# A change to a kernel

A Trainium2 kernel in Tile. Each change is traced through the code before it is run; then its result is given, and at the end why.

## The inputs

From the reference program:

~~~python
D_MODEL = 4096
BATCH = 1
SEQ = 256
DEPTH = 1
CHUNK = 64
GMLP_BLOCK = 128
GMLP_WIDTH = D_MODEL // 2
GMLP_GROUP_DIM = 128
GMLP_GROUPS = GMLP_WIDTH // GMLP_GROUP_DIM
DN_WIDTH = D_MODEL // 2
DN_HEAD_DIM = 128
DN_HEADS = DN_WIDTH // DN_HEAD_DIM
CONV_WIDTH = 4
NORM_EPS = 1e-6
IN_SIZES = (GMLP_WIDTH, GMLP_WIDTH, GMLP_WIDTH, 3 * DN_WIDTH, DN_WIDTH, DN_HEADS, DN_HEADS, D_MODEL, D_MODEL)
N_IN_COLS = 3 * GMLP_WIDTH + 4 * DN_WIDTH + 2 * DN_HEADS + 2 * D_MODEL
kernel_name = "hybrid_gmlp_gated_deltanet_trunk"
_first_inputs = setup_inputs
_narrow_inputs = setup_inputs
~~~

The reference program's inputs, by name, type and shape:

~~~text
x: float32 [1, 256, 4096]
norm_g: float32 [1, 4096]
w_in: float32 [1, 4096, 22560]
conv_w: float32 [1, 4, 6144]
a_log: float32 [1, 16]
dt_bias: float32 [1, 16]
dn_norm_g: float32 [1, 128]
ln_g: float32 [1, 2048]
ln_b: float32 [1, 2048]
w_s: float32 [1, 16, 128, 128]
b_s: float32 [1, 16, 128]
w_br_gmlp: float32 [1, 2048, 4096]
w_br_dn: float32 [1, 2048, 4096]
w_out: float32 [1, 4096, 4096]
final_g: float32 [4096]
~~~

## The kernel

This version passes the check below.

~~~python
from contextlib import ExitStack
import numpy as np
import concourse.bass as bass
import concourse.tile as tile
from concourse import mybir
from concourse._compat import with_exitstack
F32 = mybir.dt.float32
F32R = mybir.dt.float32r
AF = mybir.ActivationFunctionType
ALU = mybir.AluOpType
AX = mybir.AxisListType
PSUM = bass.MemoryType.PSUM
DRAM = bass.MemoryType.DRAM
P = 128
S = 256
D = 4096
KT = D // P
W = D // 2
NC = 512
EPS = 1e-6
U0, V0, ZG0, Q0, K0, VV0, ZD0, BA0, GG0, GD0 = (
    0, 2048, 4096, 6144, 8192, 10240, 12288, 14336, 14368, 18464)
KPD = 2
LEAD = 2
BLK = 64
TAIL = 4
class Job:
    def __init__(self, w, col, nk, src, done, before=None):
        self.w, self.col, self.nk, self.src = w, col, nk, src
        self.done, self.before = done, before
@with_exitstack
def trunk(ctx, tc, t):
    nc = tc.nc
    V, A, T, G = nc.vector, nc.scalar, nc.tensor, nc.gpsimd
    cst = ctx.enter_context(tc.tile_pool(name="cst", bufs=1))
    xtp = ctx.enter_context(tc.tile_pool(name="xtp", bufs=1))
    wp = ctx.enter_context(tc.tile_pool(name="wp", bufs=3))
    dr = ctx.enter_context(tc.tile_pool(name="dr", bufs=1, space=DRAM))
    pm = ctx.enter_context(tc.tile_pool(name="pm", bufs=6, space=PSUM))
    ps = ctx.enter_context(tc.tile_pool(name="ps", bufs=2, space=PSUM))
    def bank():
        return ps.tile([P, 512], F32, name="side")
    ng = cst.tile([P, KT], F32, name="ng")
    xs = [xtp.tile([P, 2, 4, S], F32R, name=f"xs{k}") for k in range(KT // 4)]
    ident = cst.tile([P, P], F32, name="ident")
    upr = cst.tile([P, P], F32, name="upr")
    low = cst.tile([P, P], F32, name="low")
    lowr = cst.tile([P, P], F32R, name="lowr")
    ones = cst.tile([P, P], F32, name="ones")
    half = cst.tile([P, 8], F32, name="half")
    rstd = cst.tile([P, 2], F32, name="rstd")
    dng = cst.tile([P, P], F32, name="dng")
    alog = cst.tile([P, 16], F32, name="alog")
    dtb = cst.tile([P, 16], F32, name="dtb")
    beta = cst.tile([P, 2, 16], F32, name="beta")
    gl = cst.tile([P, 2, 16], F32, name="gl")
    glh = cst.tile([P, 2, 16], F32R, name="glh")
    gll = cst.tile([P, 2, 16], F32R, name="gll")
    gam = cst.tile([P, 16], F32, name="gam")
    kdec = cst.tile([P, 16], F32, name="kdec")
    ygs = [dr.tile([P, 4, S], F32, name=f"ygs{c}") for c in range(4)]
    yds = [dr.tile([P, 4, S], F32, name=f"yds{c}") for c in range(4)]
    pres = {(q, g): dr.tile([S + 3, NC], F32, name=f"pre{q}{g}") for q in "kqv" for g in range(4)}
    sgs = [dr.tile([P, 2, NC], F32, name=f"sgs{c}") for c in range(16)]
    V.memset(ones, 1.0)
    V.memset(half, -0.5)
    def rs(out, in_, n):
        G.tensor_tensor(out=out, in0=in_, in1=half[:, 0:n], op=ALU.pow)
    lanes = [[], []]
    wait = [0, 0]
    def step():
        for i, q in enumerate(lanes):
            if wait[i] > 0:
                wait[i] -= 1
                continue
            while q:
                try:
                    n = next(q[0])
                    wait[i] = (n or 1) - 1
                    break
                except StopIteration:
                    q.pop(0)
    def drain(only=None):
        while any(q for i, q in enumerate(lanes) if only is None or i in only):
            step()
    def done_by(what):
        if lanes[0] or lanes[1]:
            print("unfinished before", what, [[g.__name__ for g in q] for q in lanes])
        drain()
    def heads(b):
        return b.rearrange("p (h e) -> p h e", h=4)
    pend = []
    def fetch(job, k, apart=False):
        raw = wp.tile([P, KPD, NC], F32, name="raw", bufs=5)
        src = job.w[k * P:(k + KPD) * P, job.col:job.col + NC].rearrange("(k p) c -> p k c", p=P)
        if apart:
            for kk in range(KPD):
                nc.sync.dma_start(out=raw[:, kk], in_=src[:, kk])
        else:
            nc.sync.dma_start(out=raw, in_=src)
        return raw
    def split0(raw):
        h = wp.tile([P, KPD, NC], F32R, name="wh")
        l = wp.tile([P, KPD, NC], F32R, name="wl")
        r = xraw.pop(0)
        for kk in range(KPD):
            A.copy(h[:, kk], raw[:, kk])
            V.tensor_tensor(out=l[:, kk], in0=raw[:, kk], in1=h[:, kk].bitcast(F32), op=ALU.subtract)
            split_xk(r, kk, kk)
        return h, l
    def split(raw, end=False):
        pool, tag = (pd, "e") if end else (wp, "")
        h = pool.tile([P, KPD, NC], F32R, name="wh" + tag, bufs=TAIL if end else 3)
        l = pool.tile([P, KPD, NC], F32R, name="wl" + tag, bufs=TAIL if end else 3)
        A.copy(h, raw)
        V.tensor_tensor(out=l, in0=raw, in1=h.bitcast(F32), op=ALU.subtract)
        return h, l
    def mms(job, k, h, l, acc, ms=(0, 1)):
        for kk in range(KPD):
            a, r = job.src(k + kk)
            f, e = k + kk == 0, k + kk == job.nk - 1
            for m in ms:
                xh = a[:, 0, r, m * P:(m + 1) * P]
                xl = a[:, 1, r, m * P:(m + 1) * P]
                T.matmul(acc[m], lhsT=xh, rhs=h[:, kk], start=f, stop=False)
                T.matmul(acc[m], lhsT=xh, rhs=l[:, kk], start=False, stop=False)
                T.matmul(acc[m], lhsT=xl, rhs=h[:, kk], start=False, stop=e)
    def stream():
        units = [(j, k) for j in jobs for k in range(0, j.nk, KPD)]
        raws, sp, acc, late = {}, {}, None, []
        for i in range(len(units) + LEAD):
            if i < len(units):
                j, k = units[i]
                if k == 0 and j.before:
                    j.before()
            if i == 0:
                for n in range(4):
                    raws[n] = fetch(*units[n], n == 0)
                    first_x(n)
            elif i + 3 < len(units):
                first_x(i + 3)
                raws[i + 3] = fetch(*units[i + 3])
            if i < len(units):
                if i == 0:
                    sp[i] = split0(raws.pop(i))
                else:
                    split_x(i)
                    sp[i] = split(raws.pop(i), i >= len(units) - TAIL)
            n = i - LEAD
            if n >= 0:
                j, k = units[n]
                if k == 0:
                    acc = [pm.tile([P, 512], F32, name="acc") for _ in range(2)]
                u = sp.pop(n)
                if n < len(units) - TAIL:
                    mms(j, k, *u, acc)
                    if k + KPD == j.nk:
                        j.done(acc)
                    step()
                else:
                    drain()
                    mms(j, k, *u, acc, (0,))
                    late.append((k, u))
        j.done(acc, 0)
        for k, u in late:
            mms(j, k, *u, acc, (1,))
        j.done(acc, 1)
    phb = ExitStack()
    pb = phb.enter_context(tc.tile_pool(name="pb", bufs=1))
    xraw = {}
    def first_x(i):
        if i < KT // KPD:
            xraw[i] = pb.tile([P, KPD, S], F32, name="xraw", bufs=4)
            src = t["xT"][i * KPD * P:(i + 1) * KPD * P, :].rearrange("(k p) s -> p k s", p=P)
            if i == 0:
                nc.scalar.dma_start(out=xraw[i][:, 0], in_=src[:, 0])
                nc.scalar.dma_start(out=ng, in_=t["norm_g"])
                nc.scalar.dma_start(out=xraw[i][:, 1], in_=src[:, 1])
            else:
                (nc.scalar if i < 4 else nc.sync).dma_start(out=xraw[i], in_=src)
    def split_x(i):
        if i < KT // KPD:
            r = xraw.pop(i)
            for kk in range(KPD):
                split_xk(r, kk, i * KPD + kk)
    def split_xk(r, kk, k):
        g = ng[:, k:k + 1]
        h, l = xs[k // 4][:, 0, k % 4], xs[k // 4][:, 1, k % 4]
        A.activation(h, r[:, kk], AF.Copy, scale=g)
        V.scalar_tensor_tensor(out=l, in0=r[:, kk], scalar=g, in1=h.bitcast(F32),
                               op0=ALU.mult, op1=ALU.subtract)
    lng = pb.tile([P, W], F32, name="lng")
    lnb = pb.tile([P, W], F32, name="lnb")
    wst = pb.tile([P, 16, P], F32, name="wst")
    bs = pb.tile([P, 16], F32, name="bs")
    vg = [pb.tile([P, W], F32, name=f"vg{m}") for m in range(2)]
    vsum = pb.tile([P, 8], F32, name="vsum")
    st = pb.tile([P, 16], F32, name="st")
    def norm_gen():
        yield 10
        G.dma_start(out=ident, in_=t["ident"])
        G.dma_start(out=upr, in_=t["upr"])
        G.dma_start(out=low, in_=t["low"])
        G.dma_start(out=dng, in_=t["dn_norm_g"].partition_broadcast(P))
        G.dma_start(out=alog, in_=t["a_log"].partition_broadcast(P))
        G.dma_start(out=dtb, in_=t["dt_bias"].partition_broadcast(P))
        yield 4
        V.tensor_copy(lowr, low)
        zz = pb.tile([3, NC], F32, name="zz")
        G.memset(zz, 0.0)
        yield 2
        for p in pres.values():
            G.dma_start(out=p[0:3], in_=zz)
        for m in range(2):
            for c in range(8):
                xt = pb.tile([P, NC], F32, name="xt", bufs=3)
                nc.sync.dma_start(out=xt, in_=t["x"][m * P:(m + 1) * P, c * NC:(c + 1) * NC])
                yield
                A.activation(xt, xt, AF.Square, accum_out=st[:, m * 8 + c:m * 8 + c + 1])
        yield
        ss = cst.tile([P, 2], F32, name="ss")
        V.tensor_reduce(out=ss, in_=st.rearrange("p (m c) -> p m c", m=2), axis=AX.X, op=ALU.add)
        V.tensor_scalar(out=ss, in0=ss, scalar1=1.0 / D, scalar2=EPS, op0=ALU.mult, op1=ALU.add)
        rs(rstd, ss, 2)
        yield
        G.dma_start(out=lng, in_=t["ln_g"].partition_broadcast(P))
        G.dma_start(out=lnb, in_=t["ln_b"].partition_broadcast(P))
        G.dma_start(out=wst, in_=t["w_sT"])
        G.dma_start(out=bs, in_=t["b_sT"])
        G.memset(wst[64:P, :, 0:64], 0.0)
        yield
    lanes[0].append(norm_gen())
    def done_v(c):
        def f(acc):
            def gen():
                for m in range(2):
                    A.activation(vg[m][:, c * NC:(c + 1) * NC], acc[m], AF.Gelu,
                                 scale=rstd[:, m:m + 1], accum_out=vsum[:, m * 4 + c:m * 4 + c + 1])
                yield
                if c == 3:
                    yield from ln_gen()
            lanes[0].append(gen())
        return f
    def ln_gen():
        mu = pb.tile([P, 2], F32, name="mu")
        s2 = pb.tile([P, 8], F32, name="s2")
        V.tensor_reduce(out=mu, in_=vsum.rearrange("p (m c) -> p m c", m=2), axis=AX.X, op=ALU.add)
        V.tensor_scalar(out=mu, in0=mu, scalar1=1.0 / W, scalar2=None, op0=ALU.mult)
        for m in range(2):
            for c in range(4):
                v = vg[m][:, c * NC:(c + 1) * NC]
                V.tensor_scalar(out=v, in0=v, scalar1=mu[:, m:m + 1], scalar2=None, op0=ALU.subtract)
                j = pb.tile([P, NC], F32, name="xt", bufs=3)
                A.activation(j, v, AF.Square, accum_out=s2[:, m * 4 + c:m * 4 + c + 1])
                yield
        r = pb.tile([P, 2], F32, name="r")
        V.tensor_reduce(out=r, in_=s2.rearrange("p (m c) -> p m c", m=2), axis=AX.X, op=ALU.add)
        V.tensor_scalar(out=r, in0=r, scalar1=1.0 / W, scalar2=EPS, op0=ALU.mult, op1=ALU.add)
        r2 = pb.tile([P, 2], F32, name="r2")
        rs(r2, r, 2)
        yield 2
        for c in range(4):
            for m in range(2):
                v = vg[m][:, c * NC:(c + 1) * NC]
                V.scalar_tensor_tensor(out=v, in0=v, scalar=r2[:, m:m + 1],
                                       in1=lng[:, c * NC:(c + 1) * NC], op0=ALU.mult, op1=ALU.mult)
                V.tensor_tensor(out=v, in0=v, in1=lnb[:, c * NC:(c + 1) * NC], op=ALU.add)
                yield
    gu = {}
    def done_u(c):
        def f(acc):
            u = pb.tile([P, 2, NC], F32, name="gu", bufs=2)
            gu[c] = u
            def gen():
                for m in range(2):
                    A.activation(u[:, m], acc[m], AF.Gelu, scale=rstd[:, m:m + 1])
                yield
            lanes[0].append(gen())
        return f
    def done_z(c):
        def f(acc):
            z = pb.tile([P, 2, NC], F32, name="zt", bufs=2)
            def gen():
                for m in range(2):
                    A.activation(z[:, m], acc[m], AF.Silu, scale=rstd[:, m:m + 1])
                yield
                u = gu.pop(c)
                for m in range(2):
                    V.tensor_tensor(out=z[:, m], in0=z[:, m], in1=u[:, m], op=ALU.mult)
                    b = bank()
                    for i in range(4):
                        g = c * 4 + i
                        T.matmul(b[:, i * P:(i + 1) * P], lhsT=wst[:, g], rhs=vg[m][:, g * P:(g + 1) * P],
                                 start=True, stop=True)
                    yield
                    for i in range(4):
                        g = c * 4 + i
                        o = z[:, m, i * P:(i + 1) * P]
                        V.scalar_tensor_tensor(out=o, in0=b[:, i * P:(i + 1) * P], scalar=bs[:, g:g + 1],
                                               in1=o, op0=ALU.add, op1=ALU.mult)
                    yield
                for m in range(2):
                    b = bank()
                    for i in range(4):
                        T.transpose(out=b[:, i * P:(i + 1) * P], in_=z[:, m, i * P:(i + 1) * P], identity=ident)
                    yield
                    y = pb.tile([P, 4, P], F32, name="yt", bufs=2)
                    A.copy(y, heads(b))
                    yield
                    nc.sync.dma_start(out=ygs[c][:, :, m * P:(m + 1) * P], in_=y)
            lanes[0].append(gen())
        return f
    def ba_gen():
        w = pb.tile([P, KT, 32], F32, name="baw")
        nc.sync.dma_start(out=w, in_=t["w_in"][:, BA0:BA0 + 32].rearrange("(k p) c -> p k c", p=P))
        yield 6
        hl = pb.tile([P, KT + 1, 2, 32], F32R, name="bahl")
        V.memset(hl[:, KT].bitcast(F32), 0.0)
        A.copy(hl[:, 0:KT, 0], w)
        yield
        V.tensor_tensor(out=hl[:, 0:KT, 1], in0=w, in1=hl[:, 0:KT, 0].bitcast(F32), op=ALU.subtract)
        yield 2
        b = bank()
        for k in range(KT):
            T.matmul(b, lhsT=hl[:, k:k + 2].rearrange("p k e c -> p (k e c)"), rhs=xs[k // 4][:, :, k % 4],
                     start=k == 0, stop=k == KT - 1)
            if k % 4 == 3:
                yield
        bt = pb.tile([BLK, 2, S], F32, name="bt")
        A.copy(bt, b[0:BLK].rearrange("p (e s) -> p e s", e=2))
        yield 2
        b = bank()
        for m in range(2):
            T.transpose(out=b[:, m * P:m * P + BLK], in_=bt[:, 0, m * P:(m + 1) * P], identity=ident[0:BLK, 0:BLK])
            T.transpose(out=b[:, m * P + BLK:(m + 1) * P], in_=bt[:, 1, m * P:(m + 1) * P],
                        identity=ident[0:BLK, 0:BLK])
        yield
        bv = b[:, 0:S].rearrange("p (m c) -> p m c", m=2)
        ba = pb.tile([P, 2, 32], F32, name="ba")
        A.copy(ba, bv[:, :, 32:64])
        V.tensor_tensor(out=ba, in0=ba, in1=bv[:, :, 64:96], op=ALU.add)
        V.tensor_tensor(out=ba, in0=ba, in1=bv[:, :, 0:32], op=ALU.add)
        z = pb.tile([P, 2, 16], F32, name="z")
        for m in range(2):
            A.activation(beta[:, m], ba[:, m, 0:16], AF.Sigmoid, scale=rstd[:, m:m + 1])
            V.scalar_tensor_tensor(out=z[:, m], in0=ba[:, m, 16:32], scalar=rstd[:, m:m + 1],
                                   in1=dtb, op0=ALU.mult, op1=ALU.add)
        yield
        zp = pb.tile([P, 2, 16], F32, name="zp")
        V.tensor_scalar(out=zp, in0=z, scalar1=0.0, scalar2=None, op0=ALU.max)
        u = pb.tile([P, 2, 16], F32, name="u")
        V.scalar_tensor_tensor(out=u, in0=zp, scalar=-2.0, in1=z, op0=ALU.mult, op1=ALU.add)
        A.activation(u, u, AF.Exp)
        ea = pb.tile([P, 16], F32, name="ea")
        A.activation(ea, alog, AF.Exp)
        yield
        q = pb.tile([P, 2, 16], F32, name="q")
        V.tensor_scalar(out=q, in0=u, scalar1=2.0, scalar2=None, op0=ALU.add)
        V.reciprocal(q, q)
        V.tensor_tensor(out=q, in0=q, in1=u, op=ALU.mult)
        q2 = pb.tile([P, 2, 16], F32, name="q2")
        V.tensor_tensor(out=q2, in0=q, in1=q, op=ALU.mult)
        p = pb.tile([P, 2, 16], F32, name="p")
        V.tensor_scalar(out=p, in0=q2, scalar1=1.0 / 19, scalar2=1.0 / 17, op0=ALU.mult, op1=ALU.add)
        for n in (15, 13, 11, 9, 7, 5, 3, 1):
            V.tensor_tensor(out=p, in0=p, in1=q2, op=ALU.mult)
            V.tensor_scalar(out=p, in0=p, scalar1=1.0 / n, scalar2=None, op0=ALU.add)
        V.tensor_tensor(out=p, in0=p, in1=q, op=ALU.mult)
        V.scalar_tensor_tensor(out=p, in0=p, scalar=2.0, in1=zp, op0=ALU.mult, op1=ALU.add)
        for m in range(2):
            V.scalar_tensor_tensor(out=gl[:, m], in0=p[:, m], scalar=-1.0, in1=ea, op0=ALU.mult, op1=ALU.mult)
        yield
        V.tensor_copy(glh, gl)
        V.tensor_tensor(out=gll, in0=gl, in1=glh.bitcast(F32), op=ALU.subtract)
        b = bank()
        T.matmul(b[:, 0:16], lhsT=upr, rhs=gl[:, 1], start=True, stop=True)
        T.matmul(b[:, 16:32], lhsT=low, rhs=gl[:, 0], start=True, stop=True)
        A.activation(gam, b[:, 0:16], AF.Exp)
        A.activation(kdec, b[:, 16:32], AF.Exp)
        yield
    pha = ExitStack()
    pa = None
    def open_a():
        nonlocal pa
        done_by("b")
        phb.close()
        pa = pha.enter_context(tc.tile_pool(name="pa", bufs=1))
    kTs, qTs, ktk, vtk, zgs = {}, {}, {}, {}, {}
    def tok4():
        return pa.tile([P, 2, NC], F32, name="tok4", bufs=4)
    def tmp2():
        return pa.tile([P, 4, P], F32, name="tmp2", bufs=4)
    def bc(a):
        return a.unsqueeze(2).broadcast_to([P, 4, P])
    def done_conv(kind, g):
        c0 = {"q": 0, "k": W, "v": 2 * W}[kind] + g * NC
        pre = pres[kind, g]
        def f(acc):
            def gen():
                x = (tok4() if kind == "q" else
                     pa.tile([P, 2, NC], F32, name=kind + "tok", bufs=2 if kind == "v" else 1))
                for m in range(2):
                    A.activation(x[:, m], acc[m], AF.Copy, scale=rstd[:, m:m + 1])
                yield
                nc.sync.dma_start(out=pre[3:].rearrange("(m p) c -> p m c", m=2), in_=x)
                yield
                for i in (3, 0, 1, 2):
                    cw = pa.tile([P, NC], F32, name="cw", bufs=2)
                    nc.sync.dma_start(out=cw, in_=t["conv_w"][i, c0:c0 + NC].partition_broadcast(P))
                    if i < 3:
                        h = tok4()
                        nc.sync.dma_start(out=h, in_=pre[i:i + S].rearrange("(m p) c -> p m c", m=2))
                    yield 2
                    for m in range(2):
                        if i == 3:
                            V.tensor_tensor(out=x[:, m], in0=x[:, m], in1=cw, op=ALU.mult)
                        else:
                            V.tensor_tensor(out=h[:, m], in0=h[:, m], in1=cw, op=ALU.mult)
                            V.tensor_tensor(out=x[:, m], in0=x[:, m], in1=h[:, m], op=ALU.add)
                yield
                A.activation(x, x, AF.Silu)
                if kind == "v":
                    vtk[g] = x
                    return
                ss = pa.tile([P, 2, 4], F32, name="ss" + kind)
                for m in range(2):
                    sq = tmp2()
                    A.activation(sq, heads(x[:, m]), AF.Square)
                    V.tensor_reduce(out=ss[:, m], in_=sq, axis=AX.X, op=ALU.add)
                yield
                sf = ss.rearrange("p m h -> p (m h)")
                V.tensor_scalar(out=sf, in0=sf, scalar1=EPS, scalar2=None, op0=ALU.add)
                r = pa.tile([P, 2, 4], F32, name="r" + kind)
                rf = r.rearrange("p m h -> p (m h)")
                rs(rf, sf, 8)
                if kind == "q":
                    G.tensor_scalar(out=rf, in0=rf, scalar1=float(P) ** -0.5, scalar2=None, op0=ALU.mult)
                yield 2
                xT = pa.tile([P, 4, S], F32, name=kind + "T")
                for m in range(2):
                    V.tensor_tensor(out=heads(x[:, m]), in0=heads(x[:, m]), in1=bc(r[:, m]), op=ALU.mult)
                    yield
                    b = bank()
                    for h in range(4):
                        T.transpose(out=b[:, h * P:(h + 1) * P], in_=x[:, m, h * P:(h + 1) * P], identity=ident)
                    yield
                    A.copy(xT[:, :, m * P:(m + 1) * P], heads(b))
                if kind == "k":
                    ktk[g], kTs[g] = x, xT
                else:
                    qTs[g] = xT
                    lanes[1].append(dn_gen(g))
                yield
            lanes[0].append(gen())
        return f
    def done_zd(g):
        def f(acc):
            z = pa.tile([P, 2, 4, P], F32, name="zg")
            zgs[g] = z
            def gen():
                for m in range(2):
                    A.activation(z[:, m], acc[m].rearrange("p (h e) -> p h e", h=4), AF.Silu,
                                 scale=rstd[:, m:m + 1])
                yield
                V.tensor_tensor(out=z.rearrange("p m h e -> p (m h) e"), in0=z.rearrange("p m h e -> p (m h) e"),
                                in1=dng.unsqueeze(1).broadcast_to([P, 8, P]), op=ALU.mult)
                yield
            lanes[0].append(gen())
        return f
    def dn_gen(g):
        kT, qT, kt, vt = kTs.pop(g), qTs.pop(g), ktk.pop(g), vtk.pop(g)
        h0 = g * 4
        bp = beta[:, :, h0:h0 + 4]
        nts, ats = [], []
        nscr = dr.tile([16, BLK, BLK], F32, name="nscr", bufs=2)
        for m in range(2):
            gh = pa.tile([P, 4, P], F32R, name="gh")
            gw = pa.tile([P, 4, P], F32R, name="gw")
            for dst, src in ((gh, glh), (gw, gll)):
                V.tensor_tensor(out=dst, in0=upr.unsqueeze(1).broadcast_to([P, 4, P]),
                                in1=bc(src.bitcast(F32)[:, m, h0:h0 + 4]), op=ALU.mult)
            yield 2
            b = bank()
            T.matmul(b, lhsT=lowr, rhs=gh.rearrange("p h e -> p (h e)"), start=True, stop=False)
            T.matmul(b, lhsT=lowr, rhs=gw.rearrange("p h e -> p (h e)"), start=False, stop=True)
            dt = tmp2()
            A.activation(dt, heads(b), AF.Exp)
            V.tensor_tensor(out=dt, in0=dt, in1=upr.unsqueeze(1).broadcast_to([P, 4, P]), op=ALU.mult)
            yield
            nt = pa.tile([P, 4, P], F32, name=f"nt{m}")
            at = pa.tile([P, 4, P], F32, name=f"at{m}")
            ms = slice(m * P, (m + 1) * P)
            for q in range(2):
                b = bank()
                for i in range(2):
                    h = q * 2 + i
                    T.matmul(b[:, i * S:i * S + P], lhsT=kT[:, h, ms], rhs=kT[:, h, ms], start=True, stop=True)
                    T.matmul(b[:, i * S + P:i * S + S], lhsT=kT[:, h, ms], rhs=qT[:, h, ms], start=True, stop=True)
                yield
                bv = b.rearrange("p (i c e) -> p i c e", i=2, c=2)
                for i in range(2):
                    h = q * 2 + i
                    V.scalar_tensor_tensor(out=nt[:, h], in0=bv[:, i, 0], scalar=bp[:, m, h:h + 1],
                                           in1=dt[:, h], op0=ALU.mult, op1=ALU.mult)
                V.tensor_tensor(out=at[:, q * 2:q * 2 + 2], in0=bv[:, :, 1], in1=dt[:, q * 2:q * 2 + 2], op=ALU.mult)
                yield
            nts.append(nt)
            ats.append(at)
        yield
        for m in range(2):
            for i in range(2):
                nc.sync.dma_start(
                    out=nscr.rearrange("(m i h) a b -> m i a h b", m=2, i=2)[m, i],
                    in_=nts[m][i * BLK:(i + 1) * BLK, :, i * BLK:(i + 1) * BLK])
        nl = pa.tile([P, BLK, BLK], F32, name="big")
        xs = pa.tile([P, 8, BLK], F32, name="xs")
        tm = pa.tile([P, 8, BLK], F32, name="tm")
        nc.sync.dma_start(out=xs, in_=t["delta"])
        yield 3
        for c in range(8):
            nc.sync.dma_start(out=nl[c * 16:(c + 1) * 16], in_=nscr)
            if c % 2:
                yield
        yield 4
        done = 0.0
        for j in range(BLK - 1):
            n = BLK - 1 - j
            tv = tm[:, :, 0:n]
            V.tensor_tensor(out=tv, in0=xs[:, :, j:j + 1].broadcast_to([P, 8, n]),
                            in1=nl[:, j, j + 1:].unsqueeze(1).broadcast_to([P, 8, n]), op=ALU.mult)
            V.tensor_tensor(out=xs[:, :, j + 1:], in0=xs[:, :, j + 1:], in1=tv, op=ALU.subtract)
            done += 2 * (8 * n / 0.96 + 70)
            if done > (700 if lanes[0] else 1100):
                done = 0.0
                yield
        xscr = dr.tile([16, BLK, BLK], F32, name="xscr", bufs=2)
        big = pa.tile([P, 8, 4, P], F32, name="big")
        xts, os, w, st_ = [big[:, 0], big[:, 1]], [big[:, 2], big[:, 3]], big[:, 4], big[:, 5]
        G.memset(big[:, 0:2], 0.0)
        yield 2
        for c in range(8):
            nc.sync.dma_start(out=xscr[:, c * 8:(c + 1) * 8], in_=xs[c * 16:(c + 1) * 16])
            if c % 2:
                yield
        yield 3
        for m in range(2):
            for i in range(2):
                nc.sync.dma_start(
                    out=xts[m][i * BLK:(i + 1) * BLK, :, i * BLK:(i + 1) * BLK],
                    in_=xscr.rearrange("(m i h) a b -> m i a h b", m=2, i=2)[m, i])
            yield
        yield 4
        for m in range(2):
            v, xt, nt, at, o = heads(vt[:, m]), xts[m], nts[m], ats[m], os[m]
            ms = slice(m * P, (m + 1) * P)
            if m == 1:
                b = bank()
                for h in range(4):
                    T.matmul(b[:, h * P:(h + 1) * P], lhsT=kT[:, h, ms], rhs=st_[:, h], start=True, stop=True)
                ks = tmp2()
                V.tensor_tensor(out=ks, in0=heads(b), in1=bc(gam[:, h0:h0 + 4]), op=ALU.mult)
                V.tensor_tensor(out=v, in0=v, in1=ks, op=ALU.subtract)
                yield 2
            b = bank()
            for h in range(4):
                T.matmul(b[:, h * P:(h + 1) * P], lhsT=xt[:, h], rhs=v[:, h], start=True, stop=True)
            y0 = tmp2()
            A.copy(y0[0:BLK], heads(b)[0:BLK])
            yield 2
            b = bank()
            for h in range(4):
                T.matmul(b[:, h * P:(h + 1) * P], lhsT=nt[0:BLK, h], rhs=y0[0:BLK, h], start=True, stop=True)
            V.tensor_tensor(out=v[BLK:P], in0=v[BLK:P], in1=heads(b)[BLK:P], op=ALU.subtract)
            yield 2
            b = bank()
            for h in range(4):
                T.matmul(b[:, h * P:(h + 1) * P], lhsT=xt[:, h], rhs=v[:, h], start=True, stop=True)
            V.tensor_tensor(out=w, in0=heads(b), in1=bc(bp[:, m]), op=ALU.mult)
            if m == 0:
                wk = tmp2()
                V.tensor_tensor(out=wk, in0=w, in1=bc(kdec[:, h0:h0 + 4]), op=ALU.mult)
            yield 2
            b = bank()
            for h in range(4):
                T.matmul(b[:, h * P:(h + 1) * P], lhsT=at[:, h], rhs=w[:, h], start=True, stop=True)
            if m == 0:
                A.copy(o, heads(b))
                yield
                b = bank()
                for h in range(4):
                    T.matmul(b[:, h * P:(h + 1) * P], lhsT=kt[:, 0, h * P:(h + 1) * P], rhs=wk[:, h], start=True, stop=True)
                A.copy(st_, heads(b))
                yield 2
            else:
                b2 = bank()
                for h in range(4):
                    T.matmul(b2[:, h * P:(h + 1) * P], lhsT=qT[:, h, ms], rhs=st_[:, h], start=True, stop=True)
                V.tensor_tensor(out=o, in0=heads(b2), in1=bc(gam[:, h0:h0 + 4]), op=ALU.mult)
                V.tensor_tensor(out=o, in0=o, in1=heads(b), op=ALU.add)
                yield 2
        s2 = pa.tile([P, 2, 4], F32, name="s2")
        for m in range(2):
            sq = tmp2()
            A.activation(sq, os[m], AF.Square)
            V.tensor_reduce(out=s2[:, m], in_=sq, axis=AX.X, op=ALU.add)
            yield
        V.tensor_scalar(out=s2, in0=s2, scalar1=1.0 / P, scalar2=EPS, op0=ALU.mult, op1=ALU.add)
        r = pa.tile([P, 2, 4], F32, name="r8")
        rs(r.rearrange("p m h -> p (m h)"), s2.rearrange("p m h -> p (m h)"), 8)
        yield
        zg = zgs.pop(g)
        for m in range(2):
            o = os[m]
            V.tensor_tensor(out=o, in0=o, in1=bc(r[:, m]), op=ALU.mult)
            V.tensor_tensor(out=o, in0=o, in1=zg[:, m], op=ALU.mult)
            yield
        for m in range(2):
            b = bank()
            for h in range(4):
                T.transpose(out=b[:, h * P:(h + 1) * P], in_=os[m][:, h], identity=ident)
            y = tmp2()
            A.copy(y, heads(b))
            yield 2
            nc.sync.dma_start(out=yds[g][:, :, m * P:(m + 1) * P], in_=y)
    def done_gate(i):
        def f(acc):
            z = (pc.tile([P, 2, NC], F32, name="sg", bufs=4) if pc else
                 tok4())
            def gen():
                for m in range(2):
                    A.activation(z[:, m], acc[m], AF.Sigmoid, scale=rstd[:, m:m + 1])
                yield
                nc.sync.dma_start(out=sgs[i], in_=z)
            lanes[0].append(gen())
        return f
    phc = ExitStack()
    pc = None
    ys = {}
    def open_c():
        nonlocal pc
        done_by("a")
        pha.close()
        pc = phc.enter_context(tc.tile_pool(name="pc", bufs=1))
        def gen():
            for i in range(8):
                yr = pc.tile([P, 4, S], F32, name="yr", bufs=1)
                nc.sync.dma_start(out=yr, in_=(ygs + yds)[i])
                ys[i] = pc.tile([P, 2, 4, S], F32R, name=f"ys{i}")
                yield 2
                A.copy(ys[i][:, 0], yr)
                yield
                V.tensor_tensor(out=ys[i][:, 1], in0=yr, in1=ys[i][:, 0].bitcast(F32), op=ALU.subtract)
                yield
        lanes[1].append(gen())
    sig, part = {}, {}
    def before_br(i):
        def f():
            sig[i] = pc.tile([P, 2, NC], F32, name="sg", bufs=4)
            nc.sync.dma_start(out=sig[i], in_=sgs[i])
        return f
    def done_br(i):
        d, second = i // 2, i % 2
        def f(acc):
            s = sig.pop(i)
            def gen():
                for m in range(2):
                    V.tensor_tensor(out=s[:, m], in0=acc[m], in1=s[:, m], op=ALU.mult)
                if not second:
                    part[d] = s
                    yield
                    return
                q = part.pop(d)
                for m in range(2):
                    V.tensor_tensor(out=s[:, m], in0=s[:, m], in1=q[:, m], op=ALU.add)
                yield
                for m in range(2):
                    b = bank()
                    for c in range(4):
                        T.transpose(out=b[:, c * P:(c + 1) * P], in_=s[:, m, c * P:(c + 1) * P], identity=ident)
                    ms = slice(m * P, (m + 1) * P)
                    A.copy(xs[d][:, 0, :, ms], heads(b))
                    V.tensor_tensor(out=xs[d][:, 1, :, ms], in0=heads(b), in1=xs[d][:, 0, :, ms].bitcast(F32),
                                    op=ALU.subtract)
                    yield
            lanes[0].append(gen())
        return f
    phd = ExitStack()
    pd = None
    fin = {}
    def open_d():
        nonlocal pd
        done_by("c")
        phc.close()
        pd = phd.enter_context(tc.tile_pool(name="pd", bufs=1))
        fin["o"] = [pd.tile([P, D], F32, name=f"fo{m}") for m in range(2)]
        fin["s"] = pd.tile([P, 16], F32, name="fs")
    xin = {}
    def before_out(c):
        def f():
            if c == 0:
                open_d()
            xin[c] = [pd.tile([P, NC], F32, name="xin", bufs=4) for _ in range(2)]
            for m in range(2):
                nc.sync.dma_start(out=xin[c][m], in_=t["x"][m * P:(m + 1) * P, c * NC:(c + 1) * NC])
            fin[c] = pd.tile([P, NC], F32, name="fg", bufs=2)
            nc.sync.dma_start(out=fin[c], in_=t["final_g"][c * NC:(c + 1) * NC].partition_broadcast(P))
        return f
    def done_out(c):
        cs = slice(c * NC, (c + 1) * NC)
        def one(acc, m):
            x = xin[c][m]
            V.tensor_tensor(out=x, in0=acc[m], in1=x, op=ALU.add)
            j = pd.tile([P, NC], F32, name="junk", bufs=2)
            A.activation(j, x, AF.Square, accum_out=fin["s"][:, m * 8 + c:m * 8 + c + 1])
            V.tensor_tensor(out=fin["o"][m][:, cs], in0=x, in1=fin[c], op=ALU.mult)
        def f(acc, only=None):
            if only is not None:
                one(acc, only)
                store(only)
                return
            def gen():
                for m in range(2):
                    one(acc, m)
                yield
            lanes[0].append(gen())
        return f
    def store(m):
        ss = pd.tile([P, 1], F32, name="ssf", bufs=2)
        V.tensor_reduce(out=ss, in_=fin["s"][:, m * 8:(m + 1) * 8], axis=AX.X, op=ALU.add)
        V.tensor_scalar(out=ss, in0=ss, scalar1=1.0 / D, scalar2=EPS, op0=ALU.mult, op1=ALU.add)
        r = pd.tile([P, 1], F32, name="rf", bufs=2)
        rs(r, ss, 1)
        for c in range(8):
            cs = slice(c * NC, (c + 1) * NC)
            o = fin["o"][m][:, cs]
            if c % 3 != 2:
                V.tensor_scalar(out=o, in0=o, scalar1=r, scalar2=None, op0=ALU.mult)
            else:
                A.activation(o, o, AF.Copy, scale=r)
            nc.sync.dma_start(out=t["out"][m * P:(m + 1) * P, cs], in_=o)
    def xsrc(k):
        return xs[k // 4], k % 4
    win = t["w_in"]
    jobs = []
    for c in range(4):
        jobs.append(Job(win, V0 + c * NC, KT, xsrc, done_v(c)))
    for c in range(4):
        jobs.append(Job(win, U0 + c * NC, KT, xsrc, done_u(c)))
        jobs.append(Job(win, ZG0 + c * NC, KT, xsrc, done_z(c)))
    for g in range(4):
        jobs.append(Job(win, VV0 + g * NC, KT, xsrc, done_conv("v", g)))
        jobs.append(Job(win, K0 + g * NC, KT, xsrc, done_conv("k", g)))
        jobs.append(Job(win, Q0 + g * NC, KT, xsrc, done_conv("q", g)))
        jobs.append(Job(win, ZD0 + g * NC, KT, xsrc, done_zd(g)))
        for i in range(g * 3, 16 if g == 3 else g * 3 + 3):
            d, second = i // 2, i % 2
            jobs.append(Job(win, (GD0 if second else GG0) + d * NC, KT, xsrc, done_gate(i),
                            open_c if i == 14 else None))
    for i in range(16):
        d, second = i // 2, i % 2
        jobs.append(Job(t["w_br_dn"] if second else t["w_br_gmlp"], d * NC, KT // 2,
                        (lambda k, s=second * 4: (ys[s + k // 4], k % 4)), done_br(i), before_br(i)))
    for c in range(8):
        jobs.append(Job(t["w_out"], c * NC, KT, xsrc, done_out(c), before_out(c)))
    def start_ba(acc, f=jobs[10].done):
        f(acc)
        lanes[1].append(ba_gen())
    jobs[10].done = start_ba
    def first_a(acc, f=jobs[12].done):
        open_a()
        f(acc)
    jobs[12].done = first_a
    stream()
    phd.close()
_SHAPES = {
    "xT": (D, S), "x": (S, D), "norm_g": (P, KT), "w_in": (D, 22560), "conv_w": (4, 3 * W),
    "a_log": (16,), "dt_bias": (16,), "dn_norm_g": (P,), "ln_g": (W,), "ln_b": (W,),
    "w_sT": (P, 16, P), "b_sT": (P, 16), "w_br_gmlp": (W, D), "w_br_dn": (W, D), "w_out": (D, D),
    "final_g": (D,), "ident": (P, P), "upr": (P, P), "low": (P, P), "delta": (P, 8, BLK),
}
def build():
    import concourse.bacc as bacc
    nc = bacc.Bacc("TRN2", target_bir_lowering=False, num_devices=1)
    aps = {n: nc.dram_tensor(n, s, F32, kind="ExternalInput").ap() for n, s in _SHAPES.items()}
    aps["out"] = nc.dram_tensor("out", (S, D), F32, kind="ExternalOutput").ap()
    with tile.TileContext(nc) as tc:
        trunk(tc, aps)
    return nc
def lay_out(i):
    c = np.ascontiguousarray
    f = {n: np.asarray(v) for n, v in i.items()}
    x = f["x"][0]
    ij = np.arange(P)
    lane = np.arange(P) // 16
    delta = np.zeros((P, 8, BLK), np.float32)
    for q in range(8):
        delta[ij, q, lane * 8 + q] = 1.0
    return {
        "xT": c(x.T), "x": c(x), "norm_g": c(f["norm_g"][0].reshape(KT, P).T), "w_in": c(f["w_in"][0]),
        "conv_w": c(f["conv_w"][0]),
        "a_log": c(f["a_log"][0]), "dt_bias": c(f["dt_bias"][0]), "dn_norm_g": c(f["dn_norm_g"][0]),
        "ln_g": c(f["ln_g"][0]), "ln_b": c(f["ln_b"][0]),
        "w_sT": c(f["w_s"][0].transpose(2, 0, 1)), "b_sT": c(f["b_s"][0].T),
        "w_br_gmlp": c(f["w_br_gmlp"][0]), "w_br_dn": c(f["w_br_dn"][0]), "w_out": c(f["w_out"][0]),
        "final_g": c(f["final_g"]),
        "ident": np.eye(P, dtype=np.float32),
        "upr": (ij[:, None] <= ij[None, :]).astype(np.float32),
        "low": (ij[:, None] > ij[None, :]).astype(np.float32),
        "delta": delta,
    }
def kernel(**inputs):
    from concourse.bass_utils import run_bass_kernel_spmd
    nc = build()
    res = run_bass_kernel_spmd(nc, [lay_out(inputs)], core_ids=[0])
    return np.asarray(res.results[0]["out"]).reshape(1, S, D)
~~~

## The check

Each version is built for the chip and then run in the instruction-level simulator with its race detector on. The run must end, and the outputs must be finite and agree with the reference within bounds. A version can fail by a data race, a semaphore race, a deadlock, NaN or inf, wrong values, a read of memory that it has not written, or a refusal by the build. The simulator fills memory that was never written with NaN and refuses most reads of bytes that still belong to an earlier tile. Tile gives a tile its slot at its first write; tiles of one tag take their slots in the order in which the code first writes them, while other ready work may be reordered; a deadlock over slots is found when the kernel is built.

## Change 1, to the kernel above

~~~diff
--- before.py
+++ after.py
@@ -41,6 +41,9 @@
     def bank():
         return ps.tile([P, 512], F32, name="side")
     ng = cst.tile([P, KT], F32, name="ng")
+    warm = cst.tile([P, 1], F32, name="warm")
+    V.memset(warm, 0.0)
+    A.copy(warm, warm)
     xs = [xtp.tile([P, 2, 4, S], F32R, name=f"xs{k}") for k in range(KT // 4)]
     ident = cst.tile([P, P], F32, name="ident")
     upr = cst.tile([P, P], F32, name="upr")
@@ -175,9 +178,9 @@
             if i == 0:
                 nc.scalar.dma_start(out=xraw[i][:, 0], in_=src[:, 0])
                 nc.scalar.dma_start(out=ng, in_=t["norm_g"])
-                nc.scalar.dma_start(out=xraw[i][:, 1], in_=src[:, 1])
+                nc.sync.dma_start(out=xraw[i][:, 1], in_=src[:, 1])
             else:
-                (nc.scalar if i < 4 else nc.sync).dma_start(out=xraw[i], in_=src)
+                nc.sync.dma_start(out=xraw[i], in_=src)
     def split_x(i):
         if i < KT // KPD:
             r = xraw.pop(i)
@@ -197,20 +200,8 @@
     vsum = pb.tile([P, 8], F32, name="vsum")
     st = pb.tile([P, 16], F32, name="st")
     def norm_gen():
-        yield 10
-        G.dma_start(out=ident, in_=t["ident"])
-        G.dma_start(out=upr, in_=t["upr"])
-        G.dma_start(out=low, in_=t["low"])
-        G.dma_start(out=dng, in_=t["dn_norm_g"].partition_broadcast(P))
-        G.dma_start(out=alog, in_=t["a_log"].partition_broadcast(P))
-        G.dma_start(out=dtb, in_=t["dt_bias"].partition_broadcast(P))
-        yield 4
-        V.tensor_copy(lowr, low)
-        zz = pb.tile([3, NC], F32, name="zz")
-        G.memset(zz, 0.0)
-        yield 2
-        for p in pres.values():
-            G.dma_start(out=p[0:3], in_=zz)
+        yield 16
+        nc.sync.dma_start(out=ident, in_=t["ident"])
         for m in range(2):
             for c in range(8):
                 xt = pb.tile([P, NC], F32, name="xt", bufs=3)
@@ -223,13 +214,29 @@
         V.tensor_scalar(out=ss, in0=ss, scalar1=1.0 / D, scalar2=EPS, op0=ALU.mult, op1=ALU.add)
         rs(rstd, ss, 2)
         yield
-        G.dma_start(out=lng, in_=t["ln_g"].partition_broadcast(P))
-        G.dma_start(out=lnb, in_=t["ln_b"].partition_broadcast(P))
-        G.dma_start(out=wst, in_=t["w_sT"])
-        G.dma_start(out=bs, in_=t["b_sT"])
+        nc.sync.dma_start(out=lng, in_=t["ln_g"].partition_broadcast(P))
+        yield 2
+        nc.sync.dma_start(out=lnb, in_=t["ln_b"].partition_broadcast(P))
+        yield 2
+        nc.sync.dma_start(out=wst, in_=t["w_sT"])
+        yield 2
         G.memset(wst[64:P, :, 0:64], 0.0)
-        yield
-    lanes[0].append(norm_gen())
+        nc.sync.dma_start(out=bs, in_=t["b_sT"])
+        nc.sync.dma_start(out=dng, in_=t["dn_norm_g"].partition_broadcast(P))
+        yield 2
+        nc.sync.dma_start(out=alog, in_=t["a_log"].partition_broadcast(P))
+        nc.sync.dma_start(out=dtb, in_=t["dt_bias"].partition_broadcast(P))
+        yield 2
+        nc.sync.dma_start(out=upr, in_=t["upr"])
+        nc.sync.dma_start(out=low, in_=t["low"])
+        zz = pb.tile([3, NC], F32, name="zz")
+        G.memset(zz, 0.0)
+        yield 4
+        V.tensor_copy(lowr, low)
+        for p in pres.values():
+            nc.sync.dma_start(out=p[0:3], in_=zz)
+            yield
+    lanes[1].append(norm_gen())
     def done_v(c):
         def f(acc):
             def gen():
~~~

### Trace

1. The hunks in order.
- Hunk 1: new tile `warm` [P,1] F32 in `cst`; a Vector memset, then an in-place `A.copy(warm, warm)`.
- Hunk 2: in `first_x`, the second half of `xraw[0]` and `xraw[1..3]` move from `nc.scalar` to `nc.sync`. `ng` and the first half stay on scalar.
- Hunk 3: `norm_gen` opens with `yield 16`, and only `ident` is loaded before the `xt` loop. `upr`, `low`, `dng`, `alog`, `dtb`, `lowr`, `zz` and the `pres` pads leave the front.
- Hunk 4: `lng`, `lnb`, `wst`, `bs`, then the moved constants, are loaded after `rstd`, on `nc.sync`, spread by yields. The generator goes to `lanes[1]` instead of `lanes[0]`.

2. `warm`. The memset covers all of [P,1] before the copy reads it, and input and output are the same SBUF bytes of one instruction, one element per partition. Tile orders the Vector write before the Scalar read. Growth is 4 bytes, padded a little. Nothing else names `warm`. Closed.

3. `first_x` queues. At i == 0 the loop runs `raws[n] = fetch(...)`, `first_x(n)` for n = 0..3. `xraw` has `bufs=4`, so four tiles fit before `split0` pops any. `split_xk(r, 0, 0)` reads `r[:, 0]` (scalar queue) and `ng` (scalar queue); `split_xk(r, 1, 1)` reads `r[:, 1]` (sync). Two queues fill disjoint halves of one tile. The Trainium skill states that no issuing engine orders DMA completion and that the full semaphore count does; Tile emits a wait per producer, so each reader waits on its own DMA. Both queues are HWDGE and no dtype changes. Closed.

4. When does `norm_gen` run now? `step()` is called once per unit n, after `j.done(acc)`. For n = 0: `lanes[1]` holds `norm_gen`, `next` returns 16, so `wait[1] = 15`. Steps n = 1..15 each take `wait[1] -= 1; continue`; at n = 15 the wait goes from 1 to 0 and the lane still does nothing. At n = 16 the generator resumes: it loads `ident`, then the first `xt`, then yields.

5. Middle and end of that loop. Each trip yields once, after its load and before its Square. Trip 0 yields at n = 16, trip 1 at n = 17, trip 15 at n = 31. At n = 32 the last Square runs and the bare `yield` follows. At n = 33 come `ss`, the two Vector ops and `rs(rstd, ss, 2)`. So the only write to `rstd` is emitted at n = 33.

6. Who reads `rstd` first? Job 0 is V column 0 with `nk = KT = 32`, which is 16 units, k = 0, 2, ..., 30. At n = 15, k + KPD = 32 = `j.nk`, so `j.done(acc)` appends `gen()` to `lanes[0]`, and `step()` follows in the same pass.

7. Is something in front of it in `lanes[0]`? Before the change `norm_gen` was the head of that list, and `while q: ... next(q[0])` ran only the head, so `done_v(0)` queued behind it until `rstd` was written. That list was the whole ordering. Now `lanes[0]` is empty before n = 15 and `wait[0]` is 0: an empty `while q` leaves it untouched. So at n = 15 lane 0 runs
`A.activation(vg[m][:, c * NC:(c + 1) * NC], acc[m], AF.Gelu, scale=rstd[:, m:m + 1], accum_out=...)`
for m = 0 and 1, 18 steps ahead of the write of step 5.

8. Could Tile move the write in front? Its dependencies come from the trace of accesses: a read traced before a write makes the write wait for the read (WAR), not the other way. No earlier write to `rstd` exists: the tile is created in `cst` and only `rs(rstd, ss, 2)` names it as an output. Nor does `warm` or any memset touch it. The read has no producer on any schedule. Its tile has not even had a first write, which is when a slot is given.

9. Does it recur? Job 1 ends at n = 31. Its `gen` runs at once: lane 0 finished the first generator at n = 16. It also reads `rstd` before n = 33. Job 2 ends at n = 47, after the write. So V columns 0..1023 are computed with an unwritten scale, and `vsum` for c = 0, 1 as well.

10. The remaining late constants. From n = 33: `lng` at 34, `lnb` 36, `wst` 38, the wst memset with `bs` and `dng` at 40, `alog`/`dtb` 42, `upr`/`low`/`zz` 44, `lowr` with the first pad at 48, and twelve pads to n = 59. `ln_gen` is reached through job 3 at n = 63 and later, so `lng` and `lnb` are in place. `wst` is loaded and then cleared in program order, the same bytes, so Tile orders the WAW. `ident` at 16 precedes every transpose.

11. `lanes[1]` sharing: `ba_gen` is appended when job 10 ends, n = 175, long after `norm_gen` finishes near n = 60. `dtb`, `alog`, `upr`, `low` are written by then. The `pres` pads precede the first conv job (job 12). `phb.close()` comes after `done_by("b")`, which drains both lanes, so `zz` and `xt` are finished with. These places hold.

12. The `xt` tag has `bufs=3` and is also used by `ln_gen`. Norm loads end at n = 31 with the last Square at 32, and `ln_gen` starts after n = 63. No slot cycle appears. The `acc` tiles (`bufs=6`, three jobs of two) are now released earlier, not later.

13. Weighing. One fault is certain on every schedule: `scale=rstd[:, m:m + 1]` at n = 15 reads a tile first written at n = 33. The simulator fills such bytes with NaN, so a NaN in `vg` would follow, but the unwritten read comes ahead of it. Whether the build might stop first, over a tile with no slot, is left open. The forecast is a read of memory never written.

Verdict before the run: it reads memory that it has not written, or goes out of bounds (chance of passing: 3 in 100).

### Result

The version read memory that it had not written, or went out of bounds.

~~~text
RuntimeError: Attempt to read data for sbuf tensor rstd_90 (id: 22) accessed memory that's uninitialized
~~~

## Trying a fix

Steps 6 and 7 found this fault: `rstd_90` in the message is the tile `rstd`, which job 0's Gelu reads at n = 15 and `rs(rstd, ss, 2)` writes at n = 33. The repair must put `lanes[0]` back behind that write, while the late constants stay in `lanes[1]`.

~~~diff
--- before.py
+++ after.py
@@ -214,4 +214,6 @@
         V.tensor_scalar(out=ss, in0=ss, scalar1=1.0 / D, scalar2=EPS, op0=ALU.mult, op1=ALU.add)
         rs(rstd, ss, 2)
+        lanes[1].append(late_gen())
+    def late_gen():
         yield
         nc.sync.dma_start(out=lng, in_=t["ln_g"].partition_broadcast(P))
@@ -237,5 +239,5 @@
             nc.sync.dma_start(out=p[0:3], in_=zz)
             yield
-    lanes[1].append(norm_gen())
+    lanes[0].append(norm_gen())
     def done_v(c):
         def f(acc):
~~~

`norm_gen` heads `lanes[0]` again and ends at n = 33, so jobs 0 and 1 read `rstd` after its write. Both release their `acc` tiles before job 3 needs a seventh at n = 48. `late_gen` loads `lng` at n = 34 and the last pad near n = 59, before every reader. A fault hidden by the early stop is the remaining risk, and a modest one. Chance of passing: 90 in 100.

The patched version passed the check.

The pass bears out the cause, and the patch cures it: readers of `rstd` again queue behind its write. Lane 0 gives up reading early, so job 0's Gelu moves from n = 15 to n = 33; the moved loads, `warm` and the late constants in lane 1 stay. "The repair must" is too strong: writing `rstd` before n = 15 would also do. No hunk was tested alone, and the patched version was not run on a chip.

## Why change 1 failed

Tile orders accesses as they are traced, so a write traced after a read waits for it and cannot supply it. In the passing kernel `norm_gen` heads lane 0, and `step()` advances only `q[0]`, so each `done_v` waits until the generator is exhausted. By the code, a chip would be harmed too (not run): V columns 0 to 1023 would be scaled by leftover SBUF bytes.

The trace in hindsight. Steps 5 to 7 decided it, and they hold: the write's step, the first read's step, and lane 0 having lost the generator that held readers back. Step 13 forecast the unwritten read ahead of any NaN but left open whether the build might stop first; the message settles that the build went through and the read itself was refused. The message does not name the reading instruction, so the job 0 Gelu is the likely one. Steps 2 and 3 found `warm` and the moved loads harmless; both remain in the patched version, which passed.

To carry over. When a generator moves to another queue of a hand-written round-robin, list what stood behind it in the old queue, and count the step of its writes against the first read by each of those followers.
